# A change to a kernel

A Trainium2 kernel in raw Bass. Each change is traced through the code before it is run; then its result is given, and at the end why.

## The inputs

From the reference program:

~~~python
D_MODEL = 1024
BATCH = 1
SEQ = 512
DEPTH = 2
GRID_W = 64
CTX_LEN = 256
N_EVEN = (DEPTH + 1) // 2
N_ODD = DEPTH // 2
EPS = 1e-6
ML_HEADS = 4
ML_DK = 64
ML_DV = 128
ML_CHUNK = 64
SC_WIDTH = D_MODEL // 2
CONV_K = 3
HYB_SIZES = (ML_HEADS * ML_DK, ML_HEADS * ML_DK, ML_HEADS * ML_DV, ML_HEADS * ML_DV, 4 * ML_HEADS, SC_WIDTH, SC_WIDTH, SC_WIDTH)
HYB_IN = sum(HYB_SIZES)
HYB_OUT = ML_HEADS * ML_DV + SC_WIDTH
ATT_HEADS = 16
KV_HEADS = 4
HEAD_DIM = 64
ATT_IN = (ATT_HEADS + 2 * KV_HEADS) * HEAD_DIM
Q_BLOCK = 128
ROPE_THETA = 10000.0
MLP_HIDDEN = 4 * D_MODEL
MEM_LEN = 256
ROPE_THETA_2 = 500000.0
MLA_HEADS = 8
MLA_NOPE = 64
MLA_ROPE = 32
MLA_V = 64
MLA_Q_LORA = 384
MLA_KV_LORA = 256
DIFF_HEADS = 8
DIFF_D = 64
DIFF_ROT = DIFF_D // 4
MEM_HEADS = 4
MEM_HD = 128
N_BRANCH = 3
D_FF = 4 * D_MODEL
DEEPNORM_ALPHA = (2 * DEPTH) ** 0.25
DEEPNORM_BETA = (8 * DEPTH) ** -0.25
LN_EPS = 1e-5
MLA_OUT = MLA_HEADS * MLA_V
DIFF_QK = DIFF_HEADS * 2 * DIFF_D
def setup_inputs(seed=0):
    out = dict(first_inputs(seed))
    for name, value in second_inputs(seed + 1).items():
        if name != "x":
            out[name + "_2"] = value
    return out
def setup_inputs(seed=0):
    import zlib
    import numpy as np
    out = dict(_drawn_inputs(seed))
    spreads = {}
    factors = {'mlstm_norm_g': 5.931,
     'q_norm_g': 8.0,
     'k_norm_g': 8.0,
     'b_gate_2': 8.0,
     'mla_q_norm_2': 8.0,
     'mla_kv_norm_2': 8.0,
     'mla_w_uq_2': 3.527,
     'diff_lambda_2': 5.394,
     'diff_subln_2': 8.0}
    for name, (base, spread) in spreads.items():
        noise = np.random.default_rng([zlib.crc32(name.encode()), seed]).standard_normal(out[name].shape)
        drawn = base * np.exp(spread * noise) if base else spread * noise
        out[name] = __import__('jax').numpy.asarray(drawn.astype(out[name].dtype))
    for name, factor in factors.items():
        out[name] = (out[name] * factor).astype(out[name].dtype)
    return out
~~~

## The kernel

This version passes the check below. Parts that the changes do not touch are left out, as marked.

~~~python
from contextlib import ExitStack, contextmanager
import concourse.bass as bass
from concourse import mybir
F32, F32R, I32 = mybir.dt.float32, mybir.dt.float32r, mybir.dt.int32
ACT, ALU, AXX, AXXY = mybir.ActivationFunctionType, mybir.AluOpType, mybir.AxisListType.X, mybir.AxisListType.XY
P = 128
D, KT = 1024, 8
CTX, SEQ = 256, 512
TOK = CTX + SEQ
HALF = TOK // 2
X0 = CTX
EPS, LN_EPS = 1e-6, 1e-5
ML_HEADS, ML_DV = 4, 128
ALPHA = (2 * 2) ** 0.25
# ... lines 15 to 20 left out
X_SEGS = ((X0, SEQ),)
# ... lines 22 to 26 left out
    def next(self, n=1):
        self.k += n
        return self.base + self.k
# ... lines 30 to 32 left out
class DiffCounts:
    def __init__(self):
        self.scored, self.exps_done, self.maxima_ready, self.combined = Count(), Count(), Count(), Count()
        self.high_done, self.low_ready, self.raw_done, self.turned_ready = Count(), Count(), Count(), Count()
        self.operands_ready, self.values_ready = Count(), Count()
        self.output_done, self.roots_done, self.diag_ready, self.scaled = Count(), Count(), Count(), Count()
    def per_layer(self, engine):
        if engine == "pe":
            return [(self.exps_done, 52), (self.combined, 80), (self.low_ready, 20), (self.raw_done, 46),
# ... lines 42 to 48 stand in the diff
        self.done, self.entered, self.free = done, entered, free
        self.at, self.count, self.uses = 0, Count(), [Count() for _ in range(4)]
    def reserve(self):
        b = self.at % 4
# ... lines 53 to 93 left out
def build(nc, a, out, n_blocks, extra):
    with ExitStack() as ctx:
# ... lines 96 to 99 left out
        psum = ctx.enter_context(nc.psum_tensor("psum", [P, 8, 512], F32))
        X = sb("X", [P, KT, TOK])
        Hh, Hl = sb("Hh", [P, KT, TOK], F32R), sb("Hl", [P, KT, TOK], F32R)
        Gh, Gl = sb("Gh", [P, KT, TOK], F32R), sb("Gl", [P, KT, TOK], F32R)
        raw = sb("raw", [P, 2, WORDS])
        Wh, Wl = sb("Wh", [P, 2, WORDS], F32R), sb("Wl", [P, 2, WORDS], F32R)
        M = sb("M", [P, 4096])
# ... lines 107 to 119 left out
        lvec = sb("lvec", [P, NLVEC])
        mod = sb("mod", [P, 12, KT, 2])
# ... lines 122 to 133 left out
        tile_done = sem("tile_done")
        bank_free = [sem(f"bank_free{b}") for b in range(4)]
        acc_done, acc_free = sem("acc_done"), sem("acc_free")
        handed, hand_free = sem("handed"), sem("hand_free")
        v_chain, a_chain = sem("v_chain"), sem("a_chain")
        for_pe, for_act = sem("for_pe"), sem("for_act")
# ... lines 140 to 146 left out
        scored, exps_done, maxima_ready, combined = sem("scored"), sem("exps_done"), sem("maxima_ready"), sem("combined")
        high_done, low_ready, raw_done, turned_ready = sem("high_done"), sem("low_ready"), sem("raw_done"), sem("turned_ready")
# ... lines 149 to 157 left out
        def _(sp):
# ... lines 159 to 163 left out
            for n in range(ADA_FIRST):
# ... lines 165 to 167 left out
                sp.dma_start(M[:, s * WORDS:(s + 1) * WORDS], a["ada"][n, :, :]).then_inc(ada_landed[s], 16)
# ... lines 169 to 171 left out
            sp.dma_start(M[:, 3072:3328], a["masks"]).then_inc(masks_loaded, 16)
# ... lines 173 to 193 left out
        def _(pool):
            pool.sem_inc(w_low, 2)
            with pool.Fori(0, n_blocks // 2) as i:
                for s in range(2):
                    pool.wait_ge(w_high, 2 * i + s + 1)
                    for q in range(4):
                        c = slice(q * WORDS // 4, (q + 1) * WORDS // 4)
                        last = pool.tensor_tensor(Wl[:, s, c], raw[:, s, c], Wh[:, s, c].bitcast(F32), ALU.subtract)
                    last.then_inc(w_low, 1)
# ... lines 203 to 214 left out
NVEC, NLVEC = VEC[None], LVEC[None]
def parts_of(t0, n):
    for p0, pn, c in PARTS:
        lo, hi = max(t0, p0), min(t0 + n, p0 + pn)
# ... lines 219 to 229 left out
def hybrid_scratch(v):
    M = v["M"]
    return [M[:, i * TOK:(i + 1) * TOK] for i in (1, 2, 3)] + [M[:, 3328:4096]]
def gate_rows(v, d):
    M = v["M"]
    return M[32 * d:32 * d + 4, 0:TOK], M[64 + 32 * d:68 + 32 * d, 0:TOK]
def latent_scratch(v):
    M = v["M"]
    kv, kv_sq, q_sq = ([M[:, t * SEQ:(t + 1) * SEQ] for t in ts] for ts in ((0, 1), (2, 3), (4, 5, 6)))
    return kv, kv_sq, q_sq, M[:, 7 * SEQ:8 * SEQ], v["sc"][:, 48:52], v["sc"][:, 52:56]
def layer_norm_scratch(v):
    M, sc = v["M"], v["sc"]
    scaled = [M[:, i * SEQ:(i + 1) * SEQ] for i in range(4)]
    diags = [M[:, i * SEQ:(i + 1) * SEQ] for i in range(4, 7)]
    return scaled, diags, [sc[:, at:at + 4] for at in (32, 36, 40, 56)], sc[:, 0:8]
def norm_scratch(v, at):
    M = v["M"]
    return [M[:, at + TOK * i:at + TOK * (i + 1)] for i in range(3)], M[:, at + 3 * TOK:at + 4 * TOK]
DIFF_TILES = 6 + 8 * 13 - 2 - 2 + 2
MLA_TILES = 3 + 8 * 9 - 1 - 3 + 1
MEM_TILES = 3 * 7 + 3
# ... lines 251 to 256 stand in the diff
TWO_PI_PARTS = (6.28125, 0.0019350051879882812, 3.019916050561733e-07)
PI_BELOW = 3.1415925
ROUND = 1.5 * 2 ** 23
def act_program(nc, block, v, n_blocks, extra):
    X, M, hand, raw, Wh, psum, vec, lvec, sc, tab = (v[n] for n in ("X", "M", "hand", "raw", "Wh", "psum", "vec", "lvec", "sc", "tab"))
    S0, S1, D32 = v["S0"], v["S1"], v["D32"]
    handed, hand_free, a_chain, for_act = v["handed"], v["hand_free"], v["a_chain"], v["for_act"]
    @block.scalar
    def _(act):
        tiles = Tiles(v["tile_done"], v["loops_entered"])
        blocks, landed = [0], [Count(), Count()]
        slots, given, wants, own = [0], Count(), Count(), Count()
        p_slot, pv = [0], Count()
        def next_weights():
# ... lines 271 to 273 left out
            act.activation(Wh[:, s], raw[:, s], ACT.Copy).then_inc(v["w_high"], 1)
        def give(src, func, n, p=slice(0, P), pieces=None, **kw):
# ... lines 276 to 280 left out
            for cols, one, k in pieces:
                last = act.activation(hand[p, s, cols], one, func, **k)
            last.then_inc(handed, 1)
        def from_bank(b, n, func, p=slice(0, P), **kw):
            give(psum[p, b, 0:n], func, n, p, **kw)
        def loop(trips, n_tiles, n_blocks, n_hand, n_wants, n_pv=0, more=()):
            assert n_blocks % 2 == 0 and n_hand % 2 == 0
            counts = [(landed[0], 8 * n_blocks), (landed[1], 8 * n_blocks), (given, n_hand), (wants, n_wants), (pv, n_pv)]
            return repeat(act, trips, tiles, n_tiles, counts + list(more))
# ... lines 290 to 304 left out
        def updated_squares(k, segs):
            act.wait_ge(for_act, wants.next())
# ... lines 307 to 317 left out
        def shifted_layer_norm(bcol, residual):
            scaled, _, (_, _, variance, _), residual_b = layer_norm_scratch(v)
            tiles.skip(1)
            act.wait_ge(for_act, wants.next())
            give(variance, ACT.Sqrt, 4, bias=sc[:, 61:62])
            for k in range(KT):
                act.wait_ge(for_act, wants.next())
                bias = v["lvec"][:, bcol + k:bcol + k + 1]
                act.activation(v["Hh"][:, k, X0:TOK], scaled[k % 4], ACT.Identity, bias=bias).then_inc(handed, 1)
                if residual:
                    last = act.activation(X[:, k, X0:TOK], scaled[k % 4], ACT.Identity, scale=ALPHA, bias=residual_b[:, k:k + 1])
                else:
                    last = act.activation(X[:, k, X0:TOK], scaled[k % 4], ACT.Identity, bias=bias)
                last.then_inc(v["x_final"], 1)
        def shifted_rms(segs, layer, which, at=1024):
            shift = 0 if which == 0 else 3
            from_bank(tiles.look(act), sum(n for _, n in segs) // P, ACT.Sqrt, scale=1.0 / D, bias=sc[:, 60:61])
            scaled, _ = norm_scratch(v, at)
            for k in range(KT):
                act.wait_ge(for_act, wants.next())
                for lo, hi, c in SPANS[2 - len(segs):]:
                    last = act.activation(v["Hh"][:, k, lo:hi], scaled[k % 3][:, lo:hi],
                                          ACT.Identity, bias=v["mod"][:, 6 * layer + shift, k, c:c + 1])
                last.then_inc(handed, 1)
# ... lines 342 to 347 left out
        def mlp(segs, squared=False, centred=False):
# ... lines 349 to 375 left out
        for d in range(2):
            act.wait_ge(for_act, wants.next())
# ... lines 378 to 381 left out
            act.wait_ge(for_act, wants.next())
# ... lines 383 to 386 left out
        def projected(h, i):
# ... lines 388 to 391 left out
            if kind != 2:
                kept = (gate_raw, cu, None, last_raw)[kind]
                act.activation(kept[:, c], psum[:, b, 0:HALF], ACT.Copy).then_inc(v["bank_free"][b], 1)
# ... lines 395 to 398 left out
        for h in range(ML_HEADS):
# ... lines 400 to 402 left out
            for group, n in ((0, CTX), (1, SEQ)):
                tiles.skip(2)
                for step, (kt, dirs) in enumerate(ML_KEYS[group]):
                    act.wait_ge(for_act, wants.next())
                    for d in dirs:
                        lo, hi, dg = ml_range(group, kt, d)
# ... lines 409 to 423 left out
                act.wait_ge(for_act, wants.next())
# ... lines 425 to 434 left out
        for m in range(KT):
            used(2)
            if m == 0:
                act.dma_start(M[:, 0:1024], v["a"]["axial"]).then_inc(v["layer_loaded"], 16)
# ... lines 439 to 442 left out
        diff_counts = DiffCounts()
        attention_act(act, v, tiles, next_weights, diff_counts)
        act.wait_ge(for_act, wants.next())
        act.dma_start(M[:, 0:512].bitcast(I32), v["a"]["pos"]).then_inc(v["layer_loaded"], 16)
        for m in range(KT):
            used()
            updated_squares(m, X_SEGS)
            if m in SINE_TILES:
                t = SINE_TILES.index(m) ^ 1
                act.wait_ge(for_act, wants.next())
                act.activation(tab[:, t * SEQ:(t + 1) * SEQ], v["stage"][:, t // 2, 0:SEQ], ACT.Sin).then_inc(v["sines"], 1)
        shifted_rms(X_SEGS, 1, 1)
        act.wait_ge(for_act, wants.next())
        act.dma_start(M[:, 0:2048].rearrange("p (k t) -> p k t", t=CTX),
                      v["a"]["memT"].rearrange("(k p) t -> p k t", p=P)).then_inc(v["layer_loaded"], 16)
# ... lines 458 to 464 stand in the diff
                       next_weights, diff_counts)
        last_weights()
def second_act(act, v, tiles, used, used_centred, give, from_bank, loop, l, mlp, shifted_layer_norm, wants,
               next_weights, diff_counts):
    lvec, sc, psum = v["lvec"], v["sc"], v["psum"]
    def gate_from(b, i, m):
        at = LVEC["b_gate"] + i * KT + m
# ... lines 472 to 479 stand in the diff
            if paired:
                used(2)
            else:
# ... lines 483 to 505 left out
    latent_queries(2)
    latent_act(act, v, tiles, from_bank, next_weights, gate_from, gate, diff_counts)
    branch(0, True, True)
    diff_act(act, v, tiles, next_weights, gate_from, diff_counts)
# ... lines 510 to 515 stand in the diff
    mlp(X_SEGS, centred=True)
    shifted_layer_norm(LVEC["ln2_b"], False)
    act.wait_ge(v["x_final"], 2 * KT + 2 * KT * l)
def attention_views(v):
# ... lines 520 to 522 left out
    M = v["M"]
    q_raw, q_sq = ([M[:, (t + j) * SEQ:(t + j + 1) * SEQ] for j in range(2)] for t in (2, 4))
# ... lines 525 to 531 left out
def attention_act(act, v, tiles, next_weights, counts):
    psum, vec = v["psum"], v["vec"]
    Gh, Ph, Kh, Qh, Vh = (v[n] for n in ("Gh", "Ph", "Kh", "Qh", "Vh"))
    exp, k32, k2, q_raw, q_sq, v_raw, neg, bias, total, roots, root_q = attention_views(v)
    def exps(g, u):
        t, qt = u // 4, u % 4
        for a in range(2):
            act.wait_ge(v["maxima_ready"], counts.maxima_ready.next())
            e = exp[u % 2][:, TOK * a:TOK * (a + 1)].rearrange("p (c k) -> p c k", c=2)
            act.activation(e, psum[:, 4 + 2 * a:6 + 2 * a, 0:HALF], ACT.Exp, scale=root_q[g % 2][t][:, 2 * qt + a:2 * qt + a + 1],
                           bias=bias[:, a:a + 1], accum_out=total[:, a:a + 1]).then_inc(v["exps_done"], 1)
    def high_weights(u):
        for i in range(3):
            b = tiles.look(act)
            act.activation(key_rows(Gh, Ph, i, u % 4), psum[:, b, :].rearrange("p (k q) -> p k q", q=P),
                           ACT.Copy).then_inc(v["high_done"], 1)
    def high_output(g, t, half):
        b = tiles.look(act)
        mine, q = slice(64 * (g % 2), 64 * (g % 2) + 64), slice(X0 + 256 * half, X0 + 256 * half + 256)
        for a in range(2):
            act.activation(Gh[64 * a:64 * a + 64, 2 * g + t, q], psum[mine, b, 256 * a:256 * a + 256],
                           ACT.Copy).then_inc(v["high_done"], 1)
    def keys():
        for j in range(2):
# ... lines 556 to 558 left out
            act.activation(k2[:, c], psum[:, b, 0:HALF], ACT.Square).then_inc(v["raw_done"], 1)
        next_weights()
    def queries(t):
        b = tiles.look(act)
        act.activation(q_raw[t], psum[:, b, :], ACT.Copy, scale=vec[:, VEC["qg"]:VEC["qg"] + 1])
        act.activation(q_sq[t], psum[:, b, :], ACT.Square).then_inc(v["raw_done"], 1)
        next_weights()
    def values():
        for j in range(2):
            b = tiles.look(act)
            act.activation(v_raw[:, j * HALF:(j + 1) * HALF], psum[:, b, 0:HALF], ACT.Copy).then_inc(v["raw_done"], 1)
# ... lines 570 to 573 left out
    def high_keys():
        act.activation(Kh[:], k32, ACT.Copy).then_inc(v["high_done"], 1)
    def high_queries(t):
        act.activation(Qh[:], q_raw[t], ACT.Copy).then_inc(v["high_done"], 1)
    def high_values():
        for c, n in ((0, 4), (4, 2)):
            b = tiles.look(act)
            act.activation(Vh[:, c:c + n, :], psum[:, b, 0:n * P].rearrange("p (k d) -> p k d", d=P), ACT.Copy).then_inc(v["high_done"], 1)
# ... lines 582 to 634 left out
    psum, X, stage, soft, S0 = (v[n] for n in ("psum", "X", "stage", "soft", "S0"))
    root_q = latent_scratch(v)[4]
    Hh, Gh, Kh, Qh, Vh = (v[n] for n in ("Hh", "Gh", "Kh", "Qh", "Vh"))
# ... lines 638 to 684 left out
        more, before = h < 7, h > 0
# ... lines 686 to 711 left out
    psum, X, stage, soft, S0, S1 = (v[n] for n in ("psum", "X", "stage", "soft", "S0", "S1"))
    Hh, Gh, Kh, Qh, Vh = (v[n] for n in ("Hh", "Gh", "Kh", "Qh", "Vh"))
# ... lines 714 to 737 left out
        act.activation(X[:, tile, 0:CTX], psum[:, b, 0:CTX], ACT.Copy).then_inc(v["raw_done"], 1)
# ... lines 739 to 753 left out
        more, before = h < 7, h > 0
# ... lines 755 to 798 left out
    psum, X, stage, soft, sc = (v[n] for n in ("psum", "X", "stage", "soft", "sc"))
    Hh, Gh, Kh, Qh, Vh = (v[n] for n in ("Hh", "Gh", "Kh", "Qh", "Vh"))
# ... lines 801 to 848 left out
def pe_program(nc, block, v, n_blocks):
    Hh, Hl, Gh, Gl, Wh, Wl = (v[n] for n in ("Hh", "Hl", "Gh", "Gl", "Wh", "Wl"))
    Ph, Pl, Qh, Ql, Kh, Kl, Vh, Vl = (v[n] for n in ("Ph", "Pl", "Qh", "Ql", "Kh", "Kl", "Vh", "Vl"))
    psum, S0, S1, M, tab, diag, onesr = (v[n] for n in ("psum", "S0", "S1", "M", "tab", "diag", "onesr"))
    ones, bones, ident, rot0, rot1, rot2 = (v[n] for n in ("ones", "bones", "ident", "rot0", "rot1", "rot2"))
    @block.tensor
    def _(pe):
        tiles = Tiles(v["tile_done"], v["loops_entered"], v["bank_free"])
# ... lines 857 to 863 left out
        def loop(trips, n_tiles, n_blocks, n_ready, n_acc=0, more=()):
            return repeat(pe, trips, tiles, n_tiles, [(low, n_blocks), (ready, n_ready), (acc, n_acc)] + list(more))
# ... lines 866 to 871 left out
        def project(w, cols, act, t0, n, per_k=None, ks=range(KT), m=P):
            b = tiles.take(pe)
            for k in ks:
                if per_k:
                    wait_ready(per_k)
                mm = mm3(psum[0:m, b, 0:n], (w[0][:, k, cols], w[1][:, k, cols]),
                         (act[0][:, k, t0:t0 + n], act[1][:, k, t0:t0 + n]), k == ks[0], k == ks[-1])
            mm.then_inc(v["tile_done"], 1)
        def project_tokens(w, cols, act_tile, token_tiles, ks=range(KT)):
# ... lines 881 to 886 left out
            mm.then_inc(v["tile_done"], 1)
# ... lines 888 to 896 left out
                            mm.then_inc(v["tile_done"], 1)
        def exact(dst_rows, n, lhsT, rhs):
            b = tiles.take(pe)
            pe.matmul(psum[0:dst_rows, b, 0:n], lhsT, rhs, start=True, stop=True).then_inc(v["tile_done"], 1)
        H, G = (Hh, Hl), (Gh, Gl)
# ... lines 902 to 911 left out
                column_sums(tiles.take(pe), 0, S0).then_inc(v["tile_done"], 1)
# ... lines 913 to 919 left out
            column_sums(b, 4, S1).then_inc(v["tile_done"], 1)
# ... lines 921 to 923 left out
        def rms_stats(segs, at=1024):
# ... lines 925 to 931 left out
            mm.then_inc(v["tile_done"], 1)
# ... lines 933 to 936 left out
        def back(segs, beside=None):
# ... lines 938 to 943 left out
        def mlp(segs, beside=None):
# ... lines 945 to 984 left out
                    mm.then_inc(v["tile_done"], 1)
# ... lines 986 to 992 left out
            mm.then_inc(v["tile_done"], 1)
# ... lines 994 to 1010 left out
            mm.then_inc(v["tile_done"], 1)
        pe.wait_ge(v["rows_done"], 2)
        point, weighed = 0, Count(2 + ML_GIVEN)
        for h in range(ML_HEADS):
# ... lines 1015 to 1035 left out
            for group, g0, n in ((0, 0, CTX), (1, X0, SEQ)):
# ... lines 1037 to 1041 left out
                def values(kt, d, count):
# ... lines 1043 to 1048 left out
                    lo, hi, _ = ml_range(group, kt, d)
                    c, first, last = slice(lo, hi), d not in started, count
# ... lines 1051 to 1053 left out
                    pe.matmul(psum[:, 6 + j, c], onesr[:], Pl[:, s, c], start=False, stop=last).then_inc(v["acc_done"], 1)
# ... lines 1055 to 1060 left out
                            True, True).then_inc(v["tile_done"], 1)
# ... lines 1062 to 1078 left out
        for ks in ((0, 1, 2, 4, 5, 6), (7,), (3,)):
# ... lines 1080 to 1085 left out
                    mm.then_inc(v["tile_done"], 1)
# ... lines 1087 to 1093 left out
        diff_counts = DiffCounts()
# ... lines 1095 to 1101 left out
        with loop(2, SECOND_TILES, 162, SECOND_READY, 0, diff_counts.per_layer("pe")):
# ... lines 1103 to 1105 left out
                column_sums(tiles.take(pe), 0, squares).then_inc(v["tile_done"], 1)
# ... lines 1107 to 1121 left out
            cq = [tuple(g[:, 4 + t, X0:TOK] for g in G) for t in range(3)]
            latent_pe(pe, v, tiles, weights, project, mm3, exact, cq, n_block, lambda: square_sums(q_sq[0]), diff_counts)
            tools = tiles, weights, project, wait_ready, mm3, psum, v["tile_done"]
            branch(pe, tools, H, G, True, lambda: None)
            last_spread = diff_pe(pe, v, tiles, weights, project, mm3, exact, diff_counts)
            branch(pe, tools, H, G, False, last_spread)
            memory_pe(pe, v, tiles, weights, project, mm3, diff_counts)
# ... lines 1129 to 1135 stand in the diff
            layer_stats()
def attention_pe(pe, v, tiles, weights, project, project_first, mm3, exact, counts):
    psum, hand, ident, ones, bones, rot0 = (v[n] for n in ("psum", "hand", "ident", "ones", "bones", "rot0"))
    H, G, Ph, Pl = (v["Hh"], v["Hl"]), (v["Gh"], v["Gl"]), v["Ph"], v["Pl"]
# ... lines 1140 to 1142 left out
    def scores(g, u):
        q = slice(u % 4 * P, (u % 4 + 1) * P)
        if g or u:
            pe.wait_ge(v["exps_done"], counts.exps_done.next(2))
        if u % 4 == 0:
            pe.wait_ge(v["operands_ready"], counts.operands_ready.next())
        for c in range(2):
            k = slice(c * HALF, (c + 1) * HALF)
            for i, (x, y) in enumerate(((Qh, Kh), (Qh, Kl), (Ql, Kh))):
                for a in range(2):
                    rows = slice(64 * a, 64 * a + 64)
                    mm = pe.matmul(psum[:, 4 + 2 * a + c, 0:HALF], x[rows, q], y[rows, k], start=i == 0, stop=i == 2)
                    if i == 2:
                        mm.then_inc(v["scored"], 1)
# ... lines 1157 to 1165 left out
            mm.then_inc(v["tile_done"], 1)
# ... lines 1167 to 1176 left out
        mm.then_inc(v["tile_done"], 1)
    def keys():
        w = weights()
        for t0, n in ALL_SEGS:
# ... lines 1181 to 1183 left out
    def square_sums(t):
        b = tiles.take(pe)
        pe.wait_ge(v["raw_done"], counts.raw_done.next(3 if t == 0 else 1))
# ... lines 1187 to 1194 left out
        mm.then_inc(v["tile_done"], 1)
# ... lines 1196 to 1205 left out
    def turned_values():
        pe.wait_ge(v["raw_done"], counts.raw_done.next(2))
# ... lines 1208 to 1211 left out
            mm.then_inc(v["tile_done"], 1)
# ... lines 1213 to 1258 left out
    psum, X, stage, S0, ident, rot1 = (v[n] for n in ("psum", "X", "stage", "S0", "ident", "rot1"))
    Hh, Hl, Qh, Ql, Kh, Kl, Vh, Vl = (v[n] for n in ("Hh", "Hl", "Qh", "Ql", "Kh", "Kl", "Vh", "Vl"))
# ... lines 1261 to 1275 left out
        mm.then_inc(v["tile_done"], 1)
# ... lines 1277 to 1285 left out
        mm.then_inc(v["tile_done"], 1)
    def turned_values(head):
        b = tiles.take(pe)
        for tt in range(4):
            mm = pe.transpose(psum[:, b, tt * P:(tt + 1) * P], X[:, 4 + 2 * (head % 2) + tt // 2, tt % 2 * P:(tt % 2 + 1) * P], ident)
        mm.then_inc(v["tile_done"], 1)
# ... lines 1292 to 1298 left out
            mm.then_inc(v["tile_done"], 1)
# ... lines 1300 to 1306 left out
        mm.then_inc(v["tile_done"], 1)
# ... lines 1308 to 1317 left out
        more, before = h < 7, h > 0
# ... lines 1319 to 1343 left out
    psum, X, stage, S1, diag = (v[n] for n in ("psum", "X", "stage", "S1", "diag"))
    Hh, Hl, Qh, Ql, Kh, Kl, Vh, Vl = (v[n] for n in ("Hh", "Hl", "Qh", "Ql", "Kh", "Kl", "Vh", "Vl"))
# ... lines 1346 to 1360 left out
        mm.then_inc(v["tile_done"], 1)
# ... lines 1362 to 1367 left out
        for tt in range(4):
            mm = pe.transpose(psum[:, b, tt * P:(tt + 1) * P], X[:, 6 + tt // 2, tt % 2 * P:(tt % 2 + 1) * P], ident)
        mm.then_inc(v["tile_done"], 1)
# ... lines 1371 to 1377 left out
        mm.then_inc(v["tile_done"], 1)
# ... lines 1379 to 1383 left out
        mm.then_inc(v["tile_done"], 1)
# ... lines 1385 to 1398 left out
        mm.then_inc(v["tile_done"], 1)
# ... lines 1400 to 1404 left out
        for tt in range(2):
            mm = pe.transpose(psum[:, b, tt * P:(tt + 1) * P], X[:, 6, tt * P:(tt + 1) * P], ident)
        mm.then_inc(v["tile_done"], 1)
# ... lines 1408 to 1411 left out
            pe.matmul(psum[:, b, :], ones, diag[:].rearrange("p b q -> p (b q)"), start=True, stop=True).then_inc(v["tile_done"], 1)
        return issue
    for h in range(8):
        more, before = h < 7, h > 0
# ... lines 1416 to 1444 left out
def memory_pe(pe, v, tiles, weights, project, mm3, counts):
    psum, X, stage, ident = (v[n] for n in ("psum", "X", "stage", "ident"))
    H, G = (v["Hh"], v["Hl"]), (v["Gh"], v["Gl"])
# ... lines 1448 to 1464 left out
            mm.then_inc(v["tile_done"], 1)
# ... lines 1466 to 1473 left out
        mm.then_inc(v["tile_done"], 1)
# ... lines 1475 to 1477 left out
        for tt in range(2):
            mm = pe.transpose(psum[:, b, tt * P:(tt + 1) * P], X[:, 6, tt * P:(tt + 1) * P], ident)
        mm.then_inc(v["tile_done"], 1)
# ... lines 1481 to 1497 left out
def branch(pe, tools, H, G, paired, between=None):
    tiles, weights, project, wait_ready, mm3, psum, tile_done = tools
    for m in range(0, KT, 2):
# ... lines 1501 to 1506 left out
        if begun:
# ... lines 1508 to 1524 left out
            product(one, left, ks - 1, ks).then_inc(tile_done, 1)
            product(two, right, ks // 2, ks).then_inc(tile_done, 1)
# ... lines 1527 to 1533 left out
def dve_program(nc, block, v, a, out):
    X, M, tab, hand, psum, S0, S1 = (v[n] for n in ("X", "M", "tab", "hand", "psum", "S0", "S1"))
    Hh, Hl, Gh, Gl, Kh, Kl, Qh, Ql, Vh, Vl, Ph, Pl = (v[n] for n in ("Hh", "Hl", "Gh", "Gl", "Kh", "Kl", "Qh", "Ql", "Vh", "Vl", "Ph", "Pl"))
    vec, lvec, mod, sc, ident, ones, diag, acol = (v[n] for n in ("vec", "lvec", "mod", "sc", "ident", "ones", "diag", "acol"))
# ... lines 1538 to 1540 left out
    def _(dve):
        tiles = Tiles(v["tile_done"], v["loops_entered"])
        chain, took, pv, spread = Count(), Count(), Count(), Count()
        slot, p_slot = [0], [0]
        A = sc[:, 0:16]
        def do(ins):
            ins.then_inc(chain_sem, 1)
            dve.wait_ge(chain_sem, chain.next())
        def tt(dst, x, y, op):
            do(dve.tensor_tensor(dst, x, y, op))
        def ts(dst, x, s0, op0, s1=None, op1=None):
            do(dve.tensor_scalar(dst, x, s0, s1, op0, op1) if op1 else dve.tensor_scalar(dst, x, s0, None, op0))
        def stt(dst, x, s, y, op0, op1):
            do(dve.scalar_tensor_tensor(out=dst, in0=x, scalar=s, in1=y, op0=op0, op1=op1))
        def cp(dst, x):
            do(dve.tensor_copy(dst, x))
        def split(hi, lo, x):
            cp(hi, x)
            tt(lo, x, hi.bitcast(F32), ALU.subtract)
# ... lines 1560 to 1568 left out
            dve.sem_inc(v["hand_free"], 1)
# ... lines 1570 to 1572 left out
        def free(b):
            dve.sem_inc(v["bank_free"][b], 1)
        def tt_last(b, dst, x, y, op):
            dve.tensor_tensor(dst, x, y, op).then_inc(v["bank_free"][b], 1)
        def for_pe():
            dve.sem_inc(v["for_pe"], 1)
        def for_act():
            dve.sem_inc(v["for_act"], 1)
        def loop(trips, n_tiles, n_hand, n_pv=0, links=512, more=()):
            return repeat(dve, trips, tiles, n_tiles, [(took, n_hand), (pv, n_pv)] + list(more), (chain_sem, chain, links))
# ... lines 1583 to 1597 left out
        def rms(segs, layer, which, at=1024):
            shift, scale = (0, 1) if which == 0 else (3, 4)
            T, diags = norm_scratch(v, at)
# ... lines 1601 to 1610 left out
            for lo, hi, c in parts:
                w = (hi - lo) // P
                col = sc[:, 40 + lo // P:40 + hi // P]
                dve.tensor_tensor(diags[:, lo:hi].rearrange("p (b q) -> p b q", q=P), ident.unsqueeze(1).broadcast_to([P, w, P]),
                                  col.unsqueeze(2).broadcast_to([P, w, P]), ALU.mult).then_inc(v["for_pe"], 1)
            for k in range(KT + 2):
                if k < KT:
# ... lines 1618 to 1631 stand in the diff
            _, (centre_diag, _, _), (centre, _, _, _), _ = layer_norm_scratch(v)
            if m == 1:
                tt(S0[:], x(0), x(1), ALU.add)
# ... lines 1635 to 1640 left out
            if m > 1:
                tt(S0[:], S0[:], x(m), ALU.add)
            if m == KT - 1:
                for_pe()
# ... lines 1645 to 1652 stand in the diff
                add_centred_square(KT - 1)
                for_pe()
        def add_centred_square(k):
            sq = take(SEQ)
            if k == 0:
                cp(S1[:], sq)
            else:
                tt(S1[:], S1[:], sq, ALU.add)
# ... lines 1661 to 1664 left out
        def layer_norm(gcol, bcol, residual):
# ... lines 1666 to 1675 left out
            for_act()
            spread_columns(shift_diag, shift)
            do(dve.reciprocal(root, take(4)))
            give_back()
            spread_columns(root_diag, root)
            dve.wait_ge(v["spread_done"], spread.next())
            for k in range(KT + 2):
                if k < KT:
# ... lines 1684 to 1706 stand in the diff
                for_act()
                if m > 0:
                    add_squares(m - 1, segs)
                if beside:
                    beside(m)
            add_squares(KT - 1, segs)
            for_pe()
        def hidden(segs):
            for m in range(KT):
                for t0, w in segs:
                    b = look()
# ... lines 1718 to 1726 stand in the diff
            with loop(3, 16 * n, 8 * n):
                for m in range(KT):
                    add_gated(m, segs, part)
                hidden(segs)
        def probabilities(lo, hi, times):
# ... lines 1732 to 1737 left out
            dve.tensor_tensor(Pl[:, s, lo:hi], e, Ph[:, s, lo:hi].bitcast(F32), ALU.subtract).then_inc(v["hand_free"], 1)
# ... lines 1739 to 1784 left out
        t0, f = tab[0:4, 0:TOK], tab[0:4, TOK:2 * TOK]
# ... lines 1786 to 1852 left out
        for h in range(ML_HEADS):
# ... lines 1854 to 1875 left out
            for group, g0, n in ((0, 0, CTX), (1, X0, SEQ)):
                steps = ML_KEYS[group]
                def masked(step):
# ... lines 1879 to 1882 left out
                    else:
# ... lines 1884 to 1886 left out
                        add.then_inc(v["for_act"], 1)
                b = look()
                dve.tensor_copy(S0[:, 0:n], psum[:, b, 0:n]).then_inc(v["bank_free"][b], 1)
# ... lines 1890 to 1893 left out
                for step, (kt, dirs) in enumerate(steps):
                    b = look()
                    for d in dirs:
                        lo, hi, _ = ml_range(group, kt, d)
# ... lines 1898 to 1907 left out
                T = tab[:, 0:n]
# ... lines 1909 to 1942 left out
        diff_counts = DiffCounts()
# ... lines 1944 to 1983 left out
        add_gated_squared(X_SEGS, 6 + 2, rotary_tables)
        rms(X_SEGS, 1, 1)
        dve.wait_ge(v["sines"], 4)
        for_act()
        mlp(X_SEGS, 6 + 5)
        dve.wait_ge(v["layer_loaded"], 48)
        for m in range(KT):
            add_gated(m, X_SEGS, 6 + 5)
            split(Hh[:, m, X0:TOK], Hl[:, m, X0:TOK], X[:, m, X0:TOK])
            for_pe()
            split(Gh[:, m, 0:CTX], Gl[:, m, 0:CTX], M[:, m * CTX:(m + 1) * CTX])
        dve.sem_inc(v["layer_used"], 1)
        diff_counts.exps_done.next(2)
        with loop(2, SECOND_TILES, 192 + 2 * KT - 72 - 32 + 3 - 8, 0, links=8192, more=diff_counts.per_layer("dve") + [(spread, 7)]) as l:
# ... lines 1998 to 2052 left out
            tt(neg_lam, neg_lam, lvec[:, LVEC["lam0"]:LVEC["lam0"] + 1], ALU.subtract)
            low_latent(2)
            for_pe()
            tt(q_sq[0], q_sq[0], q_sq[2], ALU.add)
            for_pe()
            def gate(b=None):
                b = look() if b is None else b
# ... lines 2060 to 2065 stand in the diff
                    if not es:
                        gates = [look(), look()]
                    for j in range(2):
                        b = look()
                        dst = M[:, (m + j) * SEQ:(m + j + 1) * SEQ]
# ... lines 2071 to 2073 left out
                        else:
                            tt(S0[:], psum[:, b, :], e, ALU.mult)
                            tt(dst, dst, S0[:], ALU.add)
                        give_back()
                        free(b)
                        if not es:
# ... lines 2080 to 2085 stand in the diff
            begun = diff_dve(dve, v, look, free, do, tt, tt_last, ts, stt, (sinD, cosD), neg_lam, gain, gate, for_pe, diff_counts)
# ... lines 2087 to 2095 stand in the diff
                free(b)
                centred_sums(m)
            layer_norm(LVEC["ln1_g"], LVEC["ln1_b"], True)
            mlp(X_SEGS, None)
            for m in range(KT):
                add_gated(m, X_SEGS, None)
                centred_sums(m)
            layer_norm(LVEC["ln2_g"], LVEC["ln2_b"], False)
            dve.sem_inc(v["layer_used"], 1)
def attention_dve(dve, v, look, free, do, tt, tt_last, ts, stt, counts):
    psum, vec, S0, ident, M = (v[n] for n in ("psum", "vec", "S0", "ident", "M"))
    Gh, Gl, Ph, Pl, Kh, Kl, Qh, Ql, Vh, Vl = (v[n] for n in ("Gh", "Gl", "Ph", "Pl", "Kh", "Kl", "Qh", "Ql", "Vh", "Vl"))
    exp, k32, k2, q_raw, q_sq, v_raw, neg, bias, total, roots, root_q = attention_views(v)
    cosA, sinA = M[:, 0:SEQ], M[:, SEQ:2 * SEQ]
    diag = v["hand"][:].rearrange("p s c -> p (s c)")[:, 0:TOK].rearrange("p (b q) -> p b q", q=P)
    def maxima(g, u):
        t, qt = u // 4, u % 4
        for a in range(2):
            dve.wait_ge(v["scored"], counts.scored.next(3 if a == 0 else 1))
# ... lines 2115 to 2117 left out
    def combine(u):
        dve.wait_ge(v["exps_done"], counts.exps_done.next(2))
# ... lines 2120 to 2123 left out
    def high(n=1):
        dve.wait_ge(v["high_done"], counts.high_done.next(n))
# ... lines 2126 to 2142 left out
        low, bank, hi = Gl[rows[1], 2 * g + t, q], psum[mine, b, 256:512], Gh[rows[1], 2 * g + t, q].bitcast(F32)
# ... lines 2144 to 2148 left out
    def raw_taken(n=1):
        for _ in range(n):
            b = look()
            dve.wait_ge(v["raw_done"], counts.raw_done.next())
# ... lines 2153 to 2242 left out
def latent_dve(dve, v, look, free, do, tt, tt_last, ts, tables, root_q, query_roots, gate, for_pe, counts):
    psum, stage, soft, S0, S1 = (v[n] for n in ("psum", "stage", "soft", "S0", "S1"))
    Hh, Hl, Gh, Gl, Kh, Kl, Qh, Ql, Vh, Vl = (v[n] for n in ("Hh", "Hl", "Gh", "Gl", "Kh", "Kl", "Qh", "Ql", "Vh", "Vl"))
    X = v["X"]
# ... lines 2247 to 2324 left out
        hi, lo = (x.rearrange("p (a t) -> p a t", t=CTX) for x in ((Qh[:], Ql[:]), (Kh[:, 0:SEQ], Kl[:, 0:SEQ]))[c])
# ... lines 2326 to 2340 left out
        more, before = h < 7, h > 0
# ... lines 2342 to 2370 left out
    psum, X, stage, soft, S0, ident = (v[n] for n in ("psum", "X", "stage", "soft", "S0", "ident"))
    Hh, Hl, Gh, Gl, Kh, Kl, Qh, Ql, Vh, Vl = (v[n] for n in ("Hh", "Hl", "Gh", "Gl", "Kh", "Kl", "Qh", "Ql", "Vh", "Vl"))
# ... lines 2373 to 2415 left out
        hi, lo = ((Qh[:], Ql[:]), (Kh[:, 0:SEQ], Kl[:, 0:SEQ]))[c]
# ... lines 2417 to 2444 left out
        more, before = h < 7, h > 0
# ... lines 2446 to 2503 left out
    psum, stage, soft, sc = (v[n] for n in ("psum", "stage", "soft", "sc"))
    Hh, Hl, Gh, Gl, Kh, Kl, Qh, Ql, Vh, Vl = (v[n] for n in ("Hh", "Hl", "Gh", "Gl", "Kh", "Kl", "Qh", "Ql", "Vh", "Vl"))
# ... lines 2506 to 2578 left out
        part = m[rows, cols:cols + width]
# ... lines 2580 to 2710 left out
    lvec = np.zeros((2, P, NLVEC), f32)
# ... lines 2712 to 2737 left out
~~~

## The check

Each version is built for the chip and then run in the instruction-level simulator with its race detector on. The run must end, and the outputs must be finite and agree with the reference within bounds. A version can fail by a data race, a semaphore race, a deadlock, NaN or inf, wrong values, a read of memory that it has not written, or a refusal by the build. The simulator fills memory that was never written with NaN and refuses most reads of bytes that still belong to an earlier tile. The race detector takes semaphore waits and drains, with what follows from them, as order. Queue order serves between TensorE's matmuls and transposes, except in the row-tile case below; on another engine it does not order a compute instruction's write after an earlier compute instruction's read, whatever the distance. It also counts as data races, when nothing orders them, two engines on one PSUM bank and 32-partition quadrant, reads included; two matmuls from different row tiles of one tiling mode into one bank and quadrant; and two Pool instructions in which different Q7 cores both read or both write the same 16 partitions, the cores being counted from each operand's start partition. A wait on an engine's compute instruction covers its earlier compute instructions. Most reads of SBUF or PSUM bytes last written under another tensor's name are refused, padding included.

## Change 1, to the kernel above

~~~diff
--- before.py
+++ after.py
@@ -42,7 +42,7 @@
                     (self.operands_ready, 20), (self.values_ready, 20), (self.output_done, 8), (self.diag_ready, 8)]
         if engine == "act":
             return [(self.maxima_ready, 56), (self.turned_ready, 24), (self.scaled, 8)]
-        return [(self.scored, 104), (self.exps_done, 52), (self.high_done, 152), (self.raw_done, 46),
+        return [(self.scored, 104), (self.exps_done, 52), (self.high_done, 160), (self.raw_done, 46),
                 (self.output_done, 8), (self.roots_done, 8)]
 class Tiles:
     def __init__(self, done, entered, free=None):
@@ -251,6 +251,7 @@
 SECOND_READY = 22 + 2 + 2 + 2 + KT + 2 + 8 + 4 * 8 + 2
 SECOND_TILES = ((1, 10 + MLA_TILES + 16 + DIFF_TILES + 16 + MEM_TILES + 26 + 8), (3, 16), (1, 8 + 2))
 SINE_TILES = (2, 3, 4, 5)
+OUT_ORDER = (4, 5, 0, 1, 2, 3, 6, 7)
 CENTRED = ((), (), (), (), (0, 1), (2, 3, 4), (5, 6), (7,))
 MASKED = -1.0e30
 TWO_PI = 6.283185307179586
@@ -458,7 +459,7 @@
         mlp(X_SEGS)
         act.wait_ge(v["layer_loaded"], 48)
         act.sem_inc(v["exps_done"], 2)
-        with loop(2, SECOND_TILES, 162, 192 - 104 - 10, 18 + 2 * KT, 0, diff_counts.per_layer("act")) as l:
+        with loop(2, SECOND_TILES, 162, 192 - 104 - 10, 18 + 2 * KT + 2, 0, diff_counts.per_layer("act")) as l:
             act.wait_ge(v["layer_used"], 1 + l)
             act.dma_start(lvec[:], v["a"]["lvec"][l, :, :]).then_inc(v["layer_loaded"], 16)
             second_act(act, v, tiles, used, used_centred, give, from_bank, loop, l, mlp, shifted_layer_norm, wants,
@@ -472,8 +473,14 @@
         from_bank(b, SEQ, ACT.Sigmoid, bias=lvec[:, at:at + 1])
     def gate(i, m):
         gate_from(used(), i, m)
+    def high_sums(ms):
+        act.wait_ge(v["for_act"], wants.next())
+        for m in ms:
+            act.activation(v["Gh"][:, m, X0:TOK], v["M"][:, m * SEQ:(m + 1) * SEQ], ACT.Copy).then_inc(v["high_done"], 1)
     def branch(i, paired, begun):
         for m in range(0, KT, 2):
+            if i == 2 and m == 6:
+                high_sums(OUT_ORDER[:2])
             if m or not begun:
                 gate(i, m)
                 gate(i, m + 1)
@@ -510,6 +517,7 @@
     branch(1, False, True)
     memory_act(act, v, tiles, next_weights, gate, diff_counts)
     branch(2, True, True)
+    high_sums(OUT_ORDER[2:])
     for m in range(KT):
         used_centred(m)
     shifted_layer_norm(LVEC["ln1_b"], True)
@@ -1129,7 +1137,7 @@
             branch(pe, tools, H, G, True, lambda: None)
             for m in range(KT):
                 w = weights()
-                project(w, slice(0, P), G, X0, SEQ, per_k=1 if m == 0 else 0)
+                project(w, slice(0, P), G, X0, SEQ, per_k=1 if m == 0 else 0, ks=OUT_ORDER)
                 centre(m)
             layer_stats()
             mlp(X_SEGS, centre)
@@ -1618,14 +1626,16 @@
                     for lo, hi, c in parts:
                         if k == 0:
                             dve.wait_ge(v["spread_done"], spread.next())
-                        stt(T[k % 3][:, lo:hi], X[:, k, lo:hi], A[:, 8 * c + k:8 * c + k + 1], psum[:, 5 - c, 0:hi - lo],
-                            ALU.mult, ALU.mult)
-                    for_act()
+                        last = dve.scalar_tensor_tensor(out=T[k % 3][:, lo:hi], in0=X[:, k, lo:hi], scalar=A[:, 8 * c + k:8 * c + k + 1],
+                                                        in1=psum[:, 5 - c, 0:hi - lo], op0=ALU.mult, op1=ALU.mult)
+                    last.then_inc(v["for_act"], 1)
                 if k > 1:
                     dve.wait_ge(v["handed"], took.next())
                     for lo, hi, c in parts:
-                        stt(Hl[:, k - 2, lo:hi], T[(k - 2) % 3][:, lo:hi], mod[:, 6 * layer + shift, k - 2, c:c + 1],
-                            Hh[:, k - 2, lo:hi].bitcast(F32), ALU.add, ALU.subtract)
+                        last = dve.scalar_tensor_tensor(out=Hl[:, k - 2, lo:hi], in0=T[(k - 2) % 3][:, lo:hi],
+                                                        scalar=mod[:, 6 * layer + shift, k - 2, c:c + 1],
+                                                        in1=Hh[:, k - 2, lo:hi].bitcast(F32), op0=ALU.add, op1=ALU.subtract)
+                    do(last)
                     for_pe()
         def centred_sums(m):
             x = lambda k: X[:, k, X0:TOK]
@@ -1645,8 +1655,7 @@
             if m == 4:
                 dve.wait_ge(v["spread_done"], spread.next())
             for k in CENTRED[m]:
-                tt(x(k), x(k), psum[:, 5, :], ALU.subtract)
-                for_act()
+                dve.tensor_tensor(x(k), x(k), psum[:, 5, :], ALU.subtract).then_inc(v["for_act"], 1)
                 if k > 0:
                     add_centred_square(k - 1)
             if m == KT - 1:
@@ -1684,23 +1693,23 @@
                     tt(x(k), x(k), psum[:, 6, :], ALU.subtract)
                     if k == 0:
                         dve.wait_ge(v["spread_done"], spread.next())
-                    stt(T[k % 4], x(k), lvec[:, gcol + k:gcol + k + 1], psum[:, 4, :], ALU.mult, ALU.mult)
-                    for_act()
+                    dve.scalar_tensor_tensor(out=T[k % 4], in0=x(k), scalar=lvec[:, gcol + k:gcol + k + 1], in1=psum[:, 4, :],
+                                             op0=ALU.mult, op1=ALU.mult).then_inc(v["for_act"], 1)
                 if k > 1:
                     dve.wait_ge(v["handed"], took.next())
-                    stt(Hl[:, k - 2, X0:TOK], T[(k - 2) % 4], lvec[:, bcol + k - 2:bcol + k - 1],
-                        Hh[:, k - 2, X0:TOK].bitcast(F32), ALU.add, ALU.subtract)
-                    for_pe()
+                    dve.scalar_tensor_tensor(out=Hl[:, k - 2, X0:TOK], in0=T[(k - 2) % 4], scalar=lvec[:, bcol + k - 2:bcol + k - 1],
+                                             in1=Hh[:, k - 2, X0:TOK].bitcast(F32), op0=ALU.add, op1=ALU.subtract).then_inc(v["for_pe"], 1)
         def add_gated(m, segs, part):
             for t0, n in segs:
                 b = look()
                 if part is None:
-                    stt(X[:, m, t0:t0 + n], X[:, m, t0:t0 + n], 1.0, psum[:, b, 0:n], ALU.mult, ALU.add)
+                    last = dve.scalar_tensor_tensor(out=X[:, m, t0:t0 + n], in0=X[:, m, t0:t0 + n], scalar=1.0, in1=psum[:, b, 0:n],
+                                                    op0=ALU.mult, op1=ALU.add)
                 else:
                     for lo, hi, c in parts_of(t0, n):
-                        stt(X[:, m, lo:hi], psum[:, b, lo - t0:hi - t0], mod[:, part, m, c:c + 1], X[:, m, lo:hi],
-                            ALU.mult, ALU.add)
-                free(b)
+                        last = dve.scalar_tensor_tensor(out=X[:, m, lo:hi], in0=psum[:, b, lo - t0:hi - t0], scalar=mod[:, part, m, c:c + 1],
+                                                        in1=X[:, m, lo:hi], op0=ALU.mult, op1=ALU.add)
+                last.then_inc(v["bank_free"][b], 1)
         def add_gated_squared(segs, part, beside=None):
             for m in range(KT):
                 add_gated(m, segs, part)
@@ -1718,9 +1727,9 @@
                     r = take(w)
                     free(b)
                     tt(r, r, r, ALU.mult)
-                    split(Gh[:, m, t0:t0 + w], Gl[:, m, t0:t0 + w], r)
+                    cp(Gh[:, m, t0:t0 + w], r)
+                    dve.tensor_tensor(Gl[:, m, t0:t0 + w], r, Gh[:, m, t0:t0 + w].bitcast(F32), ALU.subtract).then_inc(v["for_pe"], 1)
                     give_back()
-                    for_pe()
         def mlp(segs, part):
             n = len(segs)
             hidden(segs)
@@ -2060,6 +2069,11 @@
                 e = take(SEQ)
                 free(b)
                 return e
+            def low_sums(ms):
+                for m in ms:
+                    dve.wait_ge(v["high_done"], diff_counts.high_done.next())
+                    dve.tensor_tensor(Gl[:, m, X0:TOK], M[:, m * SEQ:(m + 1) * SEQ], Gh[:, m, X0:TOK].bitcast(F32),
+                                      ALU.subtract).then_inc(v["for_pe"], 1)
             def branch(n, begun, beside=None):
                 for m in range(0, KT, 2):
                     es = begun if m == 0 else None
@@ -2080,6 +2094,9 @@
                             free(gates[j])
                     if beside and m == 0:
                         beside()
+                    if n == 2 and m == 4:
+                        for_act()
+                        low_sums(OUT_ORDER[:2])
             begun, twin_operands = latent_dve(dve, v, look, free, do, tt, tt_last, ts, (sinM, cosM, sinD, cosD), root_q,
                                               lambda: inverse_roots(root_q), gate, for_pe, diff_counts)
             branch(0, begun, twin_operands)
@@ -2087,9 +2104,8 @@
             branch(1, begun)
             begun = memory_dve(dve, v, look, free, do, tt, ts, stt, gate, for_pe, diff_counts)
             branch(2, begun)
-            for m in range(KT):
-                split(Gh[:, m, X0:TOK], Gl[:, m, X0:TOK], M[:, m * SEQ:(m + 1) * SEQ])
-                for_pe()
+            for_act()
+            low_sums(OUT_ORDER[2:])
             for m in range(KT):
                 b = look()
                 stt(X[:, m, X0:TOK], X[:, m, X0:TOK], ALPHA, psum[:, b, :], ALU.mult, ALU.add)
~~~

### Trace

1. Hunks in order.
- `high_done` per layer goes 152 to 160 (DVE).
- `OUT_ORDER` is new.
- The ACT loop's `wants` gains 2.
- `high_sums` is new on ACT: it reads M tiles and writes `Gh[:, m, X0:TOK]`. It is called at m == 6 of branch 2 and after that branch.
- PE `project` takes `ks=OUT_ORDER`.
- `rms`: the T writes signal `for_act` on the instruction, and the Hl writes share one `do(last)`.
- `centred_sums`: the x(k) subtraction signals `for_act` itself.
- `layer_norm`: the T and Hl writes signal themselves and the chain is dropped.
- `add_gated`: the X write signals `bank_free[b]` itself and its chain wait is gone.
- `hidden`: the Gl write signals `for_pe` itself, with `give_back()` after it.
- `low_sums` is new on DVE: it reads M and Gh and writes Gl. It is called after m == 4 of branch 2 and after the branch.

2. Counts. `high_sums` raises `high_done` 2 + 6 = 8 times per layer, and `low_sums` waits 8 times: 152 + 8 = 160. `for_act` gains two increments against two new `wants`. `for_pe` had 8 increments in the old split loop and has 8 now. `OUT_ORDER` holds each of 0..7 once, so start falls on k = 4 and stop on k = 7. The counts agree.

3. Could the early sums deadlock? DVE finishes M tiles 4 and 5 at m = 4, increments `for_act`, then waits for `high_done`. ACT reaches `high_sums((4, 5))` after the gates and tiles of m = 4 and before the gates of m = 6, so its wait is met by work DVE has already done. PE does not have to consume these tiles for either engine to advance. No cycle is seen in the printed lines.

4. Do the early writes to G tiles 4 and 5 overwrite operands of branch 2? Memory attention gives 4 heads of 128, i.e. 4 tiles. The order 4, 5 first suggests that they lie in tiles 0 to 3, but the PE lines and the memory output lines are left out. Columns `X0:TOK` are disjoint from the memory tokens in `0:CTX`. Nothing printed shows a clash.

5. `rms`. At k = 0 to 2 the T tiles are three different slots. At k = 3, T[0] is overwritten. Its DVE reader was the Hl write of tile 0 at k = 2, closed by `do(last)`, and ACT's reader was covered by the `handed` wait there. With two parts, `last` is the later instruction, and a wait on it covers the earlier one. `for_pe()` follows `do(last)`. This hunk holds.

6. `layer_norm`. T[k % 4] at k = 4 overwrites tile 0's slot. Its reader, the Hl write at k = 2, is covered by the chained `tt(x(k), ...)` at k = 3. ACT's second read of that slot precedes its `handed` increment for tile 1, awaited at k = 3. Inside the loop the order holds. After the second norm, however, `dve.sem_inc(v["layer_used"], 1)` follows an unawaited Hl write that still reads `lvec`. ACT reloads `lvec` after waiting on `layer_used`. Whether the omitted lines of `repeat` close this is unseen.

7. `centred_sums`. x(0) is updated at m = 4 and signalled by its own completion. x(1) follows, and the square for k - 1 then runs chained instructions, which cover the earlier ones. ACT's read follows the completion signal. That part holds.

8. `add_gated`. It used to be `stt(X...)`, which passes through `do`: `ins.then_inc(chain_sem, 1)` and `dve.wait_ge(chain_sem, ...)`. Now only `last.then_inc(v["bank_free"][b], 1)` remains. Who reads X[:, m] next? In `add_gated_squared` the next line is `for_act()`, i.e. `dve.sem_inc(v["for_act"], 1)`. The Trainium skill (PSUM page) says that a sequencer-only increment waits only for dispatch of earlier engine instructions, not for their completion, and is no completion signal.

9. First trip, m = 0: DVE issues the X[:, 0] write with an increment on `bank_free[b]`, then increments `for_act` on the sequencer. ACT in `updated_squares` does `act.wait_ge(for_act, wants.next())` and goes on to square X tile 0. `bank_free` is waited on by PE, not by ACT, so it gives ACT no order on X. At m = 3, `add_squares(2, segs)` comes after `for_act()`, so its chained wait comes too late for the increment already sent. m = 7 has the same shape. ACT's own wait on the tile semaphore orders it after PE, not after this X write. The X write and ACT's read have no order between them.

10. Same-engine readers of X. In the last part of the layer, `add_gated(1, X_SEGS, None)` is followed by `centred_sums(1)`, whose `tt(S0[:], x(0), x(1), ALU.add)` reads x(1) with no wait between. Before the second loop, `add_gated(m, X_SEGS, 6 + 5)` is followed by `split(Hh..., X[:, m, X0:TOK])`. The VectorE page says DRAIN does not make a same-engine read after write safe without a semaphore; one intervening op helped there, and none stands here.

11. `hidden`. `r` is the slot of `hand` from `take(w)`. The Gl subtraction reads r and increments only `for_pe`. Next comes `give_back()`, apparently the printed `dve.sem_inc(v["hand_free"], 1)`. The chain wait inside `cp` covers only the copy. ACT's `give` later reuses the slot on the strength of `hand_free`, so ACT's write of `hand[p, s, cols]` is unordered with the subtraction's read. By contrast, `probabilities` puts `hand_free` on the last reader itself.

12. `low_sums`. Each wait on `high_done` follows ACT's completed Gh copy, and Gl is signalled by its own instruction. M is complete before `for_act()` because the branch's sums are chained and `give_back`/`free` follow them. This place is sound.

13. Weighing. The counts and the new sums appear to balance, and no cycle was found. The removed chain in `add_gated` leaves ACT's square of X ordered only after a sequencer increment, on every schedule and from the first gated addition. The unguarded `hand` slot and the same-engine reads of X add further pairs of the same kind. Stale values are possible as well, but the missing order should be reported first. The forecast is a data race.

Verdict before the run: it fails with a data race (chance of passing: 4 in 100).

### Result

The version failed with a data race.

~~~text
RaceCondition: Single-core race (core 0)
READ(X) without proper synchronization with prior op WRITE(X) which is DVE instruction #648, but this READ is only synchronized with DVE instructions through #647.
Prior Instruction I-20918 : DVE TensorScalarPtr wait:S[tile_done]>=226 out=[dt.float32@X_set:[[6144, 128], [1, 256]]] in=[dt.float32@psum_set+512:[[4096, 128], [1, 256]], dt.float32@mod_set+33:[[192, 128], [1, 1]], dt.float32@X_set:[[6144, 128], [1, 256]]] op0=AluOpType.mult reverse0=False op1=AluOpType.add reverse1=False apply_transpose=False is_tensor_scalar_addr=False is_scalar_tensor_tensor=True is_tensor_tensor_scan=False negate_second_output=False 
Current Instruction I-15485 : ACT Activation wait:S[hand_free]>=119 out=[dt.float32@hand_set:[[1024, 128], [1, 384]]] in=[dt.float32@X_set:[[6144, 128], [1, 384]], 0, 1, 0] func=ActivationFunctionType.Square  update:S[handed]++1
~~~

## Trying a fix

Steps 8 and 9 found it: `mod_set+33` is part 2, tile 0, column 1, so write #648 is `add_gated`'s `X[:, 0, 0:256]`. ACT's Square reads 384 columns, ordered only through #647. Completion must precede `for_act()`; steps 10, 11 and 6 need the same in `add_gated`, `hidden` and `layer_norm`.

~~~diff
--- before.py
+++ after.py
@@ -1698,6 +1698,7 @@
                 if k > 1:
                     dve.wait_ge(v["handed"], took.next())
-                    dve.scalar_tensor_tensor(out=Hl[:, k - 2, X0:TOK], in0=T[(k - 2) % 4], scalar=lvec[:, bcol + k - 2:bcol + k - 1],
-                                             in1=Hh[:, k - 2, X0:TOK].bitcast(F32), op0=ALU.add, op1=ALU.subtract).then_inc(v["for_pe"], 1)
+                    stt(Hl[:, k - 2, X0:TOK], T[(k - 2) % 4], lvec[:, bcol + k - 2:bcol + k - 1],
+                        Hh[:, k - 2, X0:TOK].bitcast(F32), ALU.add, ALU.subtract)
+                    for_pe()
         def add_gated(m, segs, part):
             for t0, n in segs:
@@ -1710,5 +1711,6 @@
                         last = dve.scalar_tensor_tensor(out=X[:, m, lo:hi], in0=psum[:, b, lo - t0:hi - t0], scalar=mod[:, part, m, c:c + 1],
                                                         in1=X[:, m, lo:hi], op0=ALU.mult, op1=ALU.add)
-                last.then_inc(v["bank_free"][b], 1)
+                do(last)
+                free(b)
         def add_gated_squared(segs, part, beside=None):
             for m in range(KT):
@@ -1728,7 +1730,7 @@
                     free(b)
                     tt(r, r, r, ALU.mult)
-                    cp(Gh[:, m, t0:t0 + w], r)
-                    dve.tensor_tensor(Gl[:, m, t0:t0 + w], r, Gh[:, m, t0:t0 + w].bitcast(F32), ALU.subtract).then_inc(v["for_pe"], 1)
+                    split(Gh[:, m, t0:t0 + w], Gl[:, m, t0:t0 + w], r)
                     give_back()
+                    for_pe()
         def mlp(segs, part):
             n = len(segs)
~~~

`do(last)` makes DVE wait for both parts of the X write before `free(b)` and `for_act()`. `hidden` returns its slot after the last read, and `layer_used` follows a finished `lvec` read. Signal counts stay as they were, and the chain gets no more links than in the passing kernel. The main risk is a hidden clash of the early sums with G operands of branch 2 in left-out lines. A pass is likelier than not. Chance of passing: 72 in 100.

The patched version passed the check.

The pass confirms that completion waits before the bare increments close the reported race; the patched version was not run on a chip. It cures the race but adds more order than needed: `add_gated` waits also in `mlp`'s loop, where the chained waits in `hidden` come before the next trip reads X again, and `layer_norm` waits at each k, not just the last. The increments moved onto instructions in `add_gated`, `hidden` and the Hl write are given up. No hunk was tested alone.

## Why change 1 failed

The deciding rule is from the Trainium skill's PSUM page: an increment by a sequencer-only instruction can fire while the engine instruction is in flight. Before the change, `stt` passed through `do`, whose `dve.wait_ge(chain_sem, chain.next())` kept `for_act()` behind the finished X write. The new increment on `bank_free[b]` gives ACT no such order, since ACT does not wait on it there. A chip could therefore let ACT read stale X; not run.

The trace in hindsight. The forecast was right. Steps 8 and 9 decided it. Step 11's "covers only the copy" is loose: that wait also covers the earlier `tt(r, r, r, ALU.mult)`, though not the subtraction, so its doubt stands. The message settles only the X pair. The faults of steps 10 and 11 and the `layer_used` doubt of step 6 were not run separately; the patched version has none of them, through `do(last)`, `split` before `give_back()`, and `stt` for the Hl write. Step 4 rested on left-out PE and memory lines, step 6 partly on `repeat`, and step 11 on the body of `give_back`, whose name is not printed at its definition; the pass supports step 4 in the simulator.

To carry over. When a change moves a semaphore increment onto an instruction and drops its completion wait, list every later reader of what the instruction wrote, every later write over what it read or wrote, and every bare `sem_inc` after it. Check that each such access, and each one that a bare `sem_inc` releases, is ordered by that same increment, by another completion wait, by an explicit drain or by what follows from them, or, between TensorE's matmuls and transposes (the row-tile case apart), by queue order.
